# A change to a kernel

A Trainium2 kernel in raw Bass. Each change is traced through the code before it is run; then its result is given, and at the end why.

## The inputs

From the reference program:

~~~python
D_MODEL = 1024
BATCH = 1
SEQ = 512
DEPTH = 2
DEC_BATCH = 8
DEC_SEQ = 1
PAST_LEN = 1024
PAGE_SIZE = 128
N_MIXERS = 2
N_SWA_LAYERS = (DEPTH + 1) // 2
N_SSM_LAYERS = DEPTH // 2
HEAD_DIM = 64
N_HEADS = D_MODEL // HEAD_DIM
N_KV_HEADS = 4
GQA_GROUP = N_HEADS // N_KV_HEADS
WINDOW = 128
ATTN_BLOCK = WINDOW
CACHE_WIN = min(WINDOW, PAST_LEN)
PROMPT_WIN = min(WINDOW, SEQ)
SSM_GROUP = 16
N_SSM_GROUPS = D_MODEL // SSM_GROUP
SSM_STATE = 64
D_FF = 2816
CONV_W = 3
RMS_EPS = 1e-6
DT_MIN = 1e-3
DT_MAX = 1e-1
kernel_name = "swa_sink_s5_convffn_hybrid_step"
F32 = jnp.float32
~~~

The reference program's inputs, by name, type and shape:

~~~text
x_prompt: float32 [1, 512, 1024]
x_sample: float32 [8, 1, 1024]
cache_k: float32 [1, 8, 128, 4, 64]
cache_v: float32 [1, 8, 128, 4, 64]
state_ssm_re: float32 [1, 8, 64, 64]
state_ssm_im: float32 [1, 8, 64, 64]
state_conv: float32 [2, 8, 2, 5632]
norm_mix: float32 [2, 1024]
norm_ffn: float32 [2, 1024]
w_qkv: float32 [1, 1024, 1536]
w_o: float32 [1, 1024, 1024]
q_norm: float32 [1, 64]
k_norm: float32 [1, 64]
sinks: float32 [1, 16]
ssm_a_re: float32 [1, 64, 64]
ssm_a_im: float32 [1, 64, 64]
ssm_log_dt: float32 [1, 64]
ssm_b_re: float32 [1, 64, 64, 16]
ssm_b_im: float32 [1, 64, 64, 16]
ssm_c_re: float32 [1, 64, 16, 64]
ssm_c_im: float32 [1, 64, 16, 64]
ssm_d: float32 [1, 1024]
w_glu: float32 [1, 1024, 2048]
w_up: float32 [2, 1024, 5632]
conv_w: float32 [2, 3, 5632]
conv_b: float32 [2, 5632]
w_down: float32 [2, 2816, 1024]
~~~

## The kernel

This version passes the check below. Parts that the changes do not touch are left out, as marked.

~~~python
import math
from contextlib import ExitStack
import concourse.bass as bass
from concourse import mybir
ALU = mybir.AluOpType
ACT = mybir.ActivationFunctionType
AX = mybir.AxisListType
F32 = mybir.dt.float32
F32R = mybir.dt.float32r
BF16 = mybir.dt.bfloat16
P = 128
D, SEQ, NS = 1024, 512, 8
TOK = SEQ + NS
HALF = TOK // 2
KT = D // P
# ... lines 16 to 20 left out
GROUPS, GC, ST = 64, 16, 64
CH = 8
NC = SEQ // CH
GP = GROUPS // 2
JQ = 4
NJ = GP // JQ
# ... lines 27 to 30 left out
PI = math.pi
STAGES = [("qkv", "wqkv", 0, 12, KT), ("wo", "wo", 0, 8, KT)]
for _l in range(2):
    if _l:
        STAGES.append(("glu", "wglu", 0, 16, KT))
    for _h in range(2):
        STAGES.append((f"up{_l}{_h}", "wup", (_l * 2 + _h) * 2 * NPAIR, 2 * NPAIR, KT))
        STAGES.append((f"dn{_l}{_h}", "wdn", (_l * 2 + _h) * KT, KT, NPAIR))
# ... lines 39 to 54 left out
def trunk_program(nc, i, o):
    with ExitStack() as ctx:
        sems = {}
        def sem(name):
            if name not in sems:
                sems[name] = ctx.enter_context(nc.semaphore(name))
            return sems[name]
        cur = [(nc.sbuf_base + 63) // 64 * 64]
        def place(name, cols, dt=F32, at=None):
            size = (cols * (2 if dt == BF16 else 4) + 31) // 32 * 32
            off = cur[0] if at is None else at
            if at is None:
                cur[0] += size
            t = nc.alloc_sbuf_tensor_at(name, [P, cols], dt, offset=off)
            return t, off
        x, _ = place("x", KT * TOK)
        w_raw, w_hi, w_lo, w_end = [], [], [], []
        for b in range(2):
            for group, name, dt in ((w_raw, "w_raw", F32), (w_hi, "w_hi", F32R), (w_lo, "w_lo", F32R)):
                t, off = place(f"{name}{b}", NPAIR * P, dt)
                group.append(t)
                w_end.append(off + 4 * KT * P)
        hx_hi, HX = place("hx_hi", KT * TOK, F32R)
        hx_lo, _ = place("hx_lo", KT * TOK, F32R)
        hid_hi, D0 = place("hid_hi", NPAIR * TOK, F32R)
        hid_lo, _ = place("hid_lo", NPAIR * TOK, F32R)
        op_hi, _ = place("op_hi", KT * TOK, F32R, at=D0)
        op_lo, _ = place("op_lo", KT * TOK, F32R, at=D0 + 4 * KT * TOK)
        D1 = cur[0]
        XW = NC + NS + 1
        UW = NC + 2 * NS
        YW = NC + NS
        cur[0] += 4 * (GROUPS * UW + 2 * GP * XW)
        qkvT, _ = place("qkvT", 12 * TOK, at=D1)
        vtok, _ = place("vtok", NB * 256, at=D1 + 48 * TOK)
        vc, _ = place("vc", NS * 256, at=D1 + 48 * TOK + 4096)
        kc, _ = place("kc", NS * 256, at=D0 + 8 * KT * TOK)
        new_rows, _ = place("new_rows", 512, at=D0 + 8 * KT * TOK + 8192)
        probs = [place(f"probs{b}", NB * 256, at=HX + 4096 * b)[0] for b in range(6)]
        probsT = [place(f"probsT{b}", 7 * P, at=HX + 24576 + 3584 * b)[0] for b in range(2)]
        mask, _ = place("mask", 256, at=HX + 31744)
        ksT, _ = place("ksT", NS * 2 * P, at=D0 + 25088)
        s_st, _ = place("s_st", P, at=D0 + 20864)
        s_pr, _ = place("s_pr", P, at=D0 + 21376)
        s_pT, _ = place("s_pT", P, at=D0 + 21888)
        q_new, _ = place("q_new", 8 * NS, at=HX + 32768)
        qn_sq, _ = place("qn_sq", 8 * NS, at=D0 + 22400)
        kp = [place("kp0", TOK, at=D0 + 8 * KT * TOK + 10240)[0]]
        k_rms = [place(f"k_rms{b}", TOK, at=D0 + 16384 + 2080 * b)[0] for b in range(2)]
        qn_rms, _ = place("qn_rms", 8 * NS, at=D0 + 20544)
        up_row = [place(f"up_row{b}", UCOL, at=D1 + 2112 * b)[0] for b in range(2)]
        conv = [place(f"conv{b}", TOK, at=D1 + 4224 + 2112 * b)[0] for b in range(2)]
        silu_g, _ = place("silu_g", TOK, at=D1 + 8448)
        hid, _ = place("hid", TOK, at=D1 + 10560)
        toep, _ = place("toep", CH * GROUPS * GC, at=D0)
        recs = [place(f"recs{b}", JQ * 2 * P, at=D0 + 32768 + 4096 * b)[0] for b in range(2)]
        ROTS = 5
        rots = [[place(f"rot{b}_{r}", JQ * NC, at=D0 + 40960 + 2048 * b + 1024 * r if b < 2 else w_end[2 * b - 4 + r])[0]
                 for r in range(2)] for b in range(ROTS)]
        wst, _ = place("wst", GP * 2 * P, at=HX)
        yc = [place(f"yc{b}", CH * P, at=HX + 4 * CH * P * b)[0] for b in range(2)]
        u_in, _ = place("u_in", GROUPS * UW, at=D1)
        xst, _ = place("xst", GP * 2 * XW, at=D1 + 4 * GROUPS * UW)
        hg, _ = place("hg", KT * TOK, at=D1 + 4 * GROUPS * UW)
        z_hi, _ = place("z_hi", KT * TOK, F32R, at=D1)
        z_lo, _ = place("z_lo", KT * TOK, F32R, at=D1 + 4 * GROUPS * UW)
        glu_in = [place(f"glu_in{b}", TOK, at=D0 + 2112 * b)[0] for b in range(2)]
        glu_out, _ = place("glu_out", TOK, at=D0 + 4224)
        ones, _ = place("ones", P)
        head_mean, _ = place("head_mean", P)
        q_rms, _ = place("q_rms", 8 * 2 * NB)
        nq_rms, _ = place("nq_rms", 8 * 2 * NB)
        kq_gain, _ = place("kq_gain", 1)
        ident, _ = place("ident", P)
        ident16, _ = place("ident16", P, BF16)
        masks, _ = place("masks", 1024, BF16)
        gains, _ = place("gains", 4 * KT)
        qk_gain, _ = place("qk_gain", 2)
        dskip, _ = place("dskip", GROUPS)
        step_sel, _ = place("step_sel", CH)
        rstd_u, _ = place("rstd_u", UW)
        sink, _ = place("sink", HEADS)
        nsink, _ = place("nsink", HEADS)
        sink_row, _ = place("sink_row", 1)
        nsink_row, _ = place("nsink_row", 1)
        eps, _ = place("eps", 1)
        soft, _ = place("soft", 6 * 12)
        s_soft, _ = place("s_soft", 8)
        sq = [place(f"sq{b}", TOK)[0] for b in range(2)]
        sqs, SQS = place("sqs", TOK)
        kp.append(place("kp1", TOK, at=SQS)[0])
        rstd, _ = place("rstd", TOK)
        cw, _ = place("cw", 44 * 3)
        cb, _ = place("cb", 44)
        cbuf, _ = place("cbuf", 2 * 44 * NS)
        pre, _ = place("pre", 44 * NS)
        crow, _ = place("crow", 44 * 10)
        h0, _ = place("h0", 2 * GP * NS)
        ah0, _ = place("ah0", 2 * GP * NS)
        x_fin, _ = place("x_fin", 2 * GP)
        mag8, _ = place("mag8", GP)
        rec, REC = place("rec", JQ * 2 * P)
        ptmp, _ = place("ptmp", 2 * JQ * 64)
# ... lines 158 to 165 stand in the diff
        vtmp = [place(f"vtmp{b}", JQ * NC, at=REC + 2048 + 1024 * b)[0] for b in range(2)]
        sel_w = ptmp[:, 0:240]
        rstd2 = sq[0][:, 0:UW]
        resp_t = rstd[:, 0:512]
        decay = [sq[0][:, 0:JQ * NC], rstd[:, 0:JQ * NC]]
        zst = [place(f"zst{b}", 2 * JQ * NC, at=CC + 2048 * b)[0] for b in range(2)]
        prm, _ = place("prm", 16 * GP, at=D0 + 8192)
        braw, _ = place("braw", 2 * GP * GC, at=D0)
        btmp, _ = place("btmp", 2 * GP * GC, at=D0 + 4096)
        assert cur[0] <= nc.sbuf_usable_end, (cur[0], nc.sbuf_usable_end)
        ps = ctx.enter_context(nc.psum_tensor("ps", [P, 8, 512], F32))
        def scratch(name, shape):
            return nc.dram_tensor(name, shape, F32).ap()
        g_scr = scratch("g_scr", (NJ, P, JQ * 2 * P))
        c_scr = scratch("c_scr", (NJ, P, JQ * 2 * P))
        e_scr = scratch("e_scr", (NJ, P, 2 * JQ * NC))
# ... lines 182 to 196 left out
        sq_done, sqs_done = sem("sq_done"), sem("sqs_done")
# ... lines 198 to 201 left out
        ones_in, attn_in, late_in = sem("ones_in"), sem("attn_in"), sem("late_in")
# ... lines 203 to 207 left out
        def loop(eng, n, first, body):
            for k in range(first):
                body(k)
            with eng.Fori(first, n) as k:
# ... lines 212 to 218 stand in the diff
            return eng.dma_start(dst[:, CH * k:CH * (k + 1), NS:NS + NC],
                                 h3[:, CH * k:CH * (k + 1), s * NC:(s + 1) * NC])
        SPG = 5
# ... lines 222 to 227 left out
        def lowest(blk):
            return P if blk == 0 else 0
        def by_step(ap):
            return ap.rearrange("p (c s) -> p s c", s=CH)
# ... lines 232 to 234 left out
        def _(sp):
            def load_tile(stage, n, b):
# ... lines 237 to 243 left out
                src = i[w][bass.ds(at, 1)].rearrange("o p c -> (o p) c")
                sp.dma_start(w_raw[b][:, 0:kt * P], src).then_inc(w_in[b], 16)
# ... lines 246 to 251 left out
            def store(dst, src):
                sp.dma_start(dst, src).then_inc(out_done, 16)
# ... lines 254 to 282 left out
            sp.sem_inc(sem("attn_stored"), 1)
# ... lines 284 to 292 left out
            def conv_out(layer):
                sp.wait_ge(crow_done, 44 * (layer + 1))
                store(o["conv_rows"][layer], crow[:])
                store(o["conv_second"][layer], cbuf[:, 44 * NS:2 * 44 * NS])
            u3 = u_in[:].rearrange("p (g c) -> p g c", g=GROUPS)
            def u_tile(k):
                sp.wait_ge(sem(f"h_out{k % 2}"), 16 * (k // 2 + 1))
                for s in range(SPG):
                    gather(sp, k, s).then_inc(sem("u_in"), 16)
# ... lines 302 to 308 stand in the diff
            for k in range(KT):
                sp.wait_ge(sem("h_done"), k + 1)
                sp.dma_start(h_scr[k * P:(k + 1) * P, :], tiles(hg, k)).then_inc(sem(f"h_out{k % 2}"), 16)
# ... lines 312 to 315 left out
            def load_rots(j):
                if j >= ROTS:
                    sp.wait_ge(sem("x_done"), j - ROTS + 1)
                for r in range(2):
                    sp.dma_start(rots[j % ROTS][r][:], e_scr[j][:, r * JQ * NC:(r + 1) * JQ * NC]
                                 ).then_inc(sem(f"e_in{j % ROTS}"), 16)
            def load_recs(j):
                if j >= 2:
                    sp.wait_ge(sem("y_mm"), j - 1)
                sp.dma_start(recs[j % 2][:], c_scr[j]).then_inc(sem(f"c_in{j % 2}"), 16)
# ... lines 326 to 334 stand in the diff
            for h in range(2):
                sp.wait_ge(sem("rsb_full"), h + 1)
                sp.wait_ge(sem("toep_zeroed"), h + 1)
                for t in range(CH):
                    n, c = GC * (t + 1), CH * h + t
# ... lines 340 to 346 left out
            for j in range(2, NJ):
                load_recs(j)
                if j + 3 < NJ:
                    load_rots(j + 3)
            conv_out(0)
            sp.wait_ge(sem("x_fin_done"), NJ)
            sp.wait_ge(sem("v_used"), NJ)
# ... lines 354 to 368 left out
        def _(pool):
            pl = sem("pool_step")
            done = [0]
            def after(ins):
                done[0] += 1
                ins.then_inc(pl, 1)
                pool.wait_ge(pl, done[0])
            pool.dma_start(ones[:], i["ones"]).then_inc(ones_in, 16)
            for n, name in enumerate(("a_re", "a_im")):
                pool.dma_start(prm[:, n * GP:(n + 1) * GP], i[name]).then_inc(prm_in, 16)
            for e in range(2):
                pool.dma_start(prm[64 * e:64 * e + 64, 2 * GP:3 * GP],
                               i["log_dt"][e:e + 1, :].to_broadcast([64, GP])).then_inc(prm_in, 16)
            for n, name in enumerate(("b_re", "b_im")):
                pool.dma_start(braw[:, n * GP * GC:(n + 1) * GP * GC], i[name]).then_inc(prm_in, 16)
            for n, name in enumerate(("c_re", "c_im")):
                pool.dma_start(cc[:, n * GP * GC:(n + 1) * GP * GC], i[name]).then_inc(prm_in, 16)
            for n, name in enumerate(("h0_re", "h0_im")):
                pool.dma_start(h0[:, n * GP * NS:(n + 1) * GP * NS], i[name]).then_inc(prm_in, 16)
            for t, name in ((ident, "ident"), (qk_gain, "qk_gain"),
                            (ident16, "ident16"), (masks, "masks")):
                pool.dma_start(t[:], i[name]).then_inc(attn_in, 16)
            pool.dma_start(sink[:], i["sinks"].to_broadcast([P, HEADS])).then_inc(attn_in, 16)
# ... lines 392 to 395 left out
            for t, name in ((dskip, "dskip"), (step_sel, "step_sel")):
                pool.dma_start(t[:], i[name]).then_inc(late_in, 16)
            def pre_rows():
# ... lines 399 to 401 left out
                for r, out in ((0, c3[:, 0]), (1, p3)):
                    after(pool.tensor_tensor(out, c3[:, r], w3[:, :, r:r + 1].to_broadcast([P, 44, NS]),
                                             ALU.mult))
                after(pool.tensor_tensor(p3, p3, c3[:, 0], ALU.add))
                pool.sem_inc(sem("pre_done"), 1)
# ... lines 407 to 415 stand in the diff
                after(tt(o_re, t0, t1, ALU.add if conj else ALU.subtract))
# ... lines 417 to 487 stand in the diff
            pool.wait_ge(crow_done, 44)
            u3 = u_in[:].rearrange("p (g c) -> p g c", g=GROUPS)
            pool.memset(u3[:, :, 0:NS], 0.0)
            pool.memset(u3[:, :, NS + NC:UW], 0.0).then_inc(sem("u_zeroed"), 1)
            def u_tile(k):
                pool.wait_ge(sem(f"h_out{k % 2}"), 16 * (k // 2 + 1))
                for s in range(SPG, CH):
                    gather(pool, k, s).then_inc(sem("u_in_late"), 16)
                g = slice(CH * k, CH * (k + 1))
                pool.dma_start(u3[0:GC, g, 0:NS], h3[:, g, SEQ:TOK]).then_inc(sem("u_in_late"), 16)
                pool.dma_start(u3[P - GC:P, g, NS + NC:UW], h3[:, g, SEQ:TOK]).then_inc(sem("u_in_late"), 16)
            for k in range(KT - 1):
                u_tile(k)
            pool.wait_ge(units_done, BASE["glu"] + 2)
            for h in range(2):
# ... lines 503 to 517 stand in the diff
            pool.memset(x4[:, :, :, NS:NS + 1], 0.0)
            h4 = h0[:].rearrange("p (r q n) -> p r q n", r=2, q=GP)
            for ri in range(2):
                ins = pool.tensor_copy(x4[:, :, ri, 0:NS], h4[:, ri])
            ins.then_inc(sem("x_seeded"), 1)
            f3 = x_fin[:].rearrange("p (q r) -> p q r", r=2)
            for j in range(NJ):
                z = zst[j % 2][:].rearrange("p (r q c) -> p r q c", r=2, q=JQ)
                e = [t[:].rearrange("p (q c) -> p q c", q=JQ) for t in rots[j % ROTS]]
                t0 = ptmp[:, 0:JQ * 64].rearrange("p (q c) -> p q c", q=JQ)
                t1 = ptmp[:, JQ * 64:JQ * 128].rearrange("p (q c) -> p q c", q=JQ)
                out = x4[:, JQ * j:JQ * (j + 1), :, NS + 1:NS + 1 + NC]
                pool.wait_ge(sem("z_done"), j + 1)
                tt = pool.tensor_tensor
                tt(t0, z[:, 0], e[0], ALU.mult)
                after(tt(t1, z[:, 1], e[1], ALU.mult))
                after(tt(out[:, :, 0, :], t0, t1, ALU.subtract))
                tt(t0, z[:, 1], e[0], ALU.mult)
                after(tt(t1, z[:, 0], e[1], ALU.mult))
                tt(out[:, :, 1, :], t0, t1, ALU.add).then_inc(sem("x_done"), 1)
# ... lines 538 to 543 left out
        def _(act):
# ... lines 545 to 548 left out
            def norm_in(n, k, b, slots=2):
                if not (n == 0 and isinstance(k, int) and k < 2):
                    act.wait_ge(sqs_done, n * KT + k + 1 - slots)
                if n != 2:
                    act.activation(sq[b][:], tiles(x, k), ACT.Square).then_inc(sq_done, 1)
                if n in HX_NORM:
# ... lines 555 to 560 stand in the diff
                    act.activation(hg[:, bass.ds(k * TOK + SEQ, NS)], x[:, bass.ds(k * TOK + SEQ, NS)],
                                   ACT.Copy, scale=g).then_inc(sem("h_done"), 1)
                    act.activation(sq[b][:], tiles(x, k), ACT.Square).then_inc(sq_done, 1)
# ... lines 564 to 618 left out
            def prepare(it, b, u):
# ... lines 620 to 623 left out
                elif u == 1:
# ... lines 625 to 630 left out
                elif u == 3:
# ... lines 632 to 635 left out
                elif u >= 4:
# ... lines 637 to 641 left out
                    elif u in (6, 7):
                        keys_turned(u - 6)
                    elif u == 9:
# ... lines 645 to 654 left out
            def attn_exp(a):
                act.wait_ge(sem("maxed"), a + 1)
                low, s, r = soft_of(a)
                for blk in range(NB):
                    v = probs[a % 6][:, blk * 256 + lowest(blk):blk * 256 + 256]
                    act.activation(v, v, ACT.Exp, bias=low[:, blk:blk + 1], scale=-1.0,
                                   accum_out=s[:, blk:blk + 1])
# ... lines 662 to 714 left out
            def ffn(layer, half):
# ... lines 716 to 737 left out
                if layer == 0 and half == 0:
                    act.wait_ge(sem("attn_stored"), 1)
# ... lines 740 to 753 left out
            def responses_out(h):
                act.wait_ge(sem("resp_done"), 4 * h + 4)
# ... lines 756 to 758 left out
            def decays(j):
# ... lines 760 to 764 left out
                act.activation(decay[b].rearrange("p (q c) -> p q c", q=JQ)[:, :, 1:NC],
                               mag8[:, JQ * j:JQ * (j + 1)].rearrange("p (q o) -> p q o", o=1).to_broadcast(
                                   [P, JQ, NC - 1]), ACT.Copy).then_inc(sem("decay_made"), 1)
# ... lines 768 to 808 left out
        def _(dve):
            dv = sem("dve_step")
            done = [0]
            def after(ins):
                done[0] += 1
                ins.then_inc(dv, 1)
                dve.wait_ge(dv, done[0])
# ... lines 816 to 877 left out
            a_re, a_im, dt = pk[0], pk[1], pk[2]
# ... lines 879 to 884 left out
            def cmul(out, a_r, a_i, src, n):
                s4 = src[:].rearrange("p (r q c) -> p r q c", r=2, q=GP)
                o4 = out[:].rearrange("p (r q c) -> p r q c", r=2, q=GP)
                t4 = btmp[:, 0:2 * GP * n].rearrange("p (r q c) -> p r q c", r=2, q=GP)
                tt(t4[:, 0], s4[:, 0], a_r, ALU.mult)
                after(tt(t4[:, 1], s4[:, 1], a_i, ALU.mult))
                after(tt(o4[:, 0], t4[:, 0], t4[:, 1], ALU.subtract))
                tt(t4[:, 0], s4[:, 1], a_r, ALU.mult)
                after(tt(t4[:, 1], s4[:, 0], a_i, ALU.mult))
                after(tt(o4[:, 1], t4[:, 0], t4[:, 1], ALU.add))
            def angles():
                dve.wait_ge(prm_in, 160)
                dve.wait_ge(sem("prm_act"), 1)
                tt(pk[3], a_re, dt, ALU.mult).then_inc(sem("prm_dve"), 1)
# ... lines 899 to 1001 left out
            def masked(j, half):
                dve.wait_ge(sem(f"scored{half}"), j + 1)
                for e in range(2):
                    a = 2 * j + e
                    for blk in (2 * half, 2 * half + 1):
                        lo, c0 = lowest(blk), (blk % 2) * 256
                        n = 8 * j + 2 * blk + e
                        h = a_head(a)
                        ins = dve.tensor_tensor_reduce(
                            probs[a % 6][:, blk * 256 + lo:blk * 256 + 256],
                            ps[:, 2 * e + half, c0 + lo:c0 + 256], mask[:, lo:256],
                            nq_rms[:, n:n + 1], nsink[:, h:h + 1], ALU.add, ALU.min,
                            soft_of(a)[0][:, blk:blk + 1])
                    if half:
                        ins.then_inc(sem("maxed"), 1)
                    elif e == 1:
                        ins.then_inc(sem("first_taken"), 1)
            def weights(a):
# ... lines 1020 to 1023 left out
                for blk in range(NB):
                    v = probs[a % 6][:, blk * 256 + lowest(blk):blk * 256 + 256]
                    ins = ts(v, v, r[:, blk:blk + 1], None, ALU.mult)
# ... lines 1027 to 1080 left out
            def residual(name, n=None):
# ... lines 1082 to 1085 left out
                def work(it, b, u):
                    if n is not None:
# ... lines 1088 to 1090 left out
            def ffn(layer, half):
                hb = (2 * layer + half) * NPAIR
                if half == 0:
                    dve.wait_ge(sem("pre_done"), layer + 1)
                    if layer == 0:
                        dve.wait_ge(sem("attn_stored"), 1)
# ... lines 1097 to 1111 left out
                def work(it, b, u):
                    t = 2 * it + b + 22 * half
# ... lines 1114 to 1126 left out
                    else:
                        dve.wait_ge(silu_done, hb + it + 1)
                        dve.wait_ge(conv_done, n + 1)
                        if not (hb == 0 and isinstance(it, int) and it == 0):
                            dve.wait_ge(hid_ready, hb + it)
# ... lines 1132 to 1142 stand in the diff
                tt(v, v, rstd_u[:].rearrange("p (o c) -> p o c", o=1).to_broadcast([P, CH, UW]),
                   ALU.mult).then_inc(sem("u_ready"), 1)
            def weights_out(j):
                dve.wait_ge(sem("g_turned"), j + 1)
                dve.tensor_copy(wst[:, j * 1024 + 512:(j + 1) * 1024],
                                ps[:, turn_bank(j) + 1, :]).then_inc(sem("wst_dve"), 1)
            def responses_out(h):
                dve.wait_ge(sem("resp_turned"), h + 1)
# ... lines 1151 to 1165 stand in the diff
                    dve.wait_ge(sd_done, 3)
                    dve.reciprocal(rstd_u[:], rstd2).then_inc(rstd_done, 1)
                    dve.wait_ge(rstd_done, 3)
# ... lines 1169 to 1179 stand in the diff
                dve.wait_ge(sem("x_fin_done"), j + 1)
                c0 = j * TOK
                in_steps = "p (c b s) -> p b s c"
                tt(z_lo[:, c0:c0 + SEQ].rearrange(in_steps, b=2, s=CH // 2), turned,
                   z_hi[:, c0:c0 + SEQ].bitcast(F32).rearrange(in_steps, b=2, s=CH // 2), ALU.subtract)
                tt(z_lo[:, c0 + SEQ:c0 + TOK], ps[:, 6, 0:NS],
                   z_hi[:, c0 + SEQ:c0 + TOK].bitcast(F32), ALU.subtract).then_inc(op_ready, 1)
            a4 = ah0[:].rearrange("p (r q n) -> p r q n", r=2, q=GP)
            for j in range(NJ):
                b = j % 2
                v = [ps[:, 2 * b + ri, 0:288].rearrange("p (q c) -> p q c", q=JQ) for ri in range(2)]
# ... lines 1191 to 1195 left out
                tt(vt[0], v[0][:, :, 0:NC], e[0], ALU.mult)
                after(tt(vt[1], v[1][:, :, 0:NC], e[1], ALU.mult))
                after(tt(vr[0], vt[0], vt[1], ALU.add))
                tt(vt[0], v[1][:, :, 0:NC], e[0], ALU.mult)
                after(tt(vt[1], v[0][:, :, 0:NC], e[1], ALU.mult))
                after(tt(vr[1], vt[0], vt[1], ALU.subtract))
                for ri in range(2):
# ... lines 1203 to 1213 stand in the diff
                ins.then_inc(sem("z_done"), 1)
# ... lines 1215 to 1227 stand in the diff
                dve.wait_ge(units_done, u + 3)
                if b == 0:
                    dve.tensor_copy(halves(glu_in[0][:]), acc(0)).then_inc(evac, 1)
# ... lines 1231 to 1242 left out
        def _(pe):
# ... lines 1244 to 1260 left out
            def step_stat():
                pe.wait_ge(sqs_done, KT * 3)
                pe.wait_ge(sem("sel_made"), 1)
                for c0 in (0, NS + NC):
                    pe.matmul(ps[:, 0, c0:c0 + NS], ones[:], sqs[:, SEQ:TOK], start=True, stop=True)
                for t in range(CH):
                    at = (CH - 1 - t) * GC
                    ins = pe.matmul(ps[:, 0, NS:NS + NC], sel_w[:, at:at + P], by_step(sqs[:, 0:SEQ])[:, t],
                                    start=(t == 0), stop=(t == CH - 1))
# ... lines 1270 to 1297 left out
            def query_stat(t):
# ... lines 1299 to 1304 left out
                for blk in range(NB):
                    c0 = (t % 4) * 8 + 2 * blk
                    ins = pe.matmul(ps[:, bank, c0:c0 + 2], s[:, blk * P:(blk + 1) * P],
                              head_mean[:].rearrange("p (e c) -> p e c", e=2)[:, :, 0], start=True, stop=True)
                ins.then_inc(sem("qk_stat"), 1)
            def qt(t, c0, n, e=None):
                rows = slice(0, P) if e is None else slice(64 * e, 64 * e + 64)
                return qkvT[rows, t * TOK + c0:t * TOK + c0 + n]
            def values_turn():
# ... lines 1314 to 1316 left out
                for blk in range(NB):
                    for v in range(2):
                        c0 = (blk % 2) * 256 + v * P
                        ins = pe.transpose(ps[:, 6 + blk // 2, c0:c0 + P], qt(10 + v, blk * P, P), ident[:])
                ins.then_inc(sem("v_turned"), 1)
            def rows_turn():
                pe.wait_ge(sem("qk_normed"), 2)
                for v in range(4):
                    ins = pe.transpose(ps[0:NS, 6, v * P:(v + 1) * P], qt((10, 11, 8, 9)[v], SEQ, NS), ident[:])
                ins.then_inc(sem("rows_turned"), 1)
            def keys_turn(r):
# ... lines 1328 to 1332 left out
                for m in range(8):
                    c0 = (8 * r + m) * P
                    ins = pe.transpose(ps[:, 4 + m // 4, (m % 4) * P:(m % 4) * P + P], kc[:, c0:c0 + P], ident[:])
                ins.then_inc(sem("ks_turned"), 1)
            for u in range(12):
# ... lines 1338 to 1341 left out
                elif u in (2, 3):
                    key_stat(u - 2)
                elif u == 4:
                    values_turn()
                elif u >= 5:
# ... lines 1347 to 1351 left out
            def scores(j, half):
# ... lines 1353 to 1360 left out
                for blk in (2 * half, 2 * half + 1):
# ... lines 1362 to 1364 left out
                    for e in range(2):
                        r = slice(64 * e, 64 * e + 64)
                        ins = pe.matmul(ps[:, 2 * e + half, c1 - w:c1],
                                        qkvT[r, (4 * p + g) * TOK + blk * P:(4 * p + g) * TOK + (blk + 1) * P],
                                        kp[p][r, k0 * P:k0 * P + w], start=True, stop=True)
                ins.then_inc(sem(f"scored{half}"), 1)
# ... lines 1371 to 1382 left out
            for n in range(NS):
                for p in range(2):
                    for e in range(2):
                        r = slice(64 * e, 64 * e + 64)
# ... lines 1387 to 1390 left out
            def sample_turn(r):
                if r == 0:
                    pe.wait_ge(sem("s_st_done"), 1)
                    pe.transpose(ps[:, 7, P:2 * P], s_st[:], ident[:]).then_inc(sem("s_turned"), 1)
                else:
                    pe.wait_ge(sem("s_pr_done"), 1)
                    pe.transpose(ps[:, 7, 2 * P:3 * P], s_pr[:], ident[:]).then_inc(sem("s_pturned"), 1)
# ... lines 1398 to 1411 left out
            def turn(a):
# ... lines 1413 to 1415 left out
                elif a >= 2:
                    pe.wait_ge(sem("pT_odd"), a // 2)
                for blk in range(NB):
                    for prev in ((0,) if blk == 0 else (1, 0)):
                        slot = 2 * blk - prev
                        c0 = blk * 256 + (0 if prev else P)
                        ins = pe.transpose(ps[:, 4 + slot // 4, (slot % 4) * P:(slot % 4) * P + P],
                                           probs[a % 6][:, c0:c0 + P], ident[:])
                ins.then_inc(sem("p_turned"), 1)
            def pv(j):
# ... lines 1426 to 1430 left out
                for blk in range(NB):
                    for prev in ((0,) if blk == 0 else (1, 0)):
                        slot = 2 * blk - prev
                        for e in range(2):
                            v0 = (blk - prev) * 256 + (2 * p + e) * HD
                            ins = pe.matmul(ps[64 * e:64 * e + 64, out_bank(j), blk * P:(blk + 1) * P],
                                            vtok[:, v0:v0 + HD], probsT[e][:, slot * P:(slot + 1) * P],
                                            start=(prev == 1 or blk == 0), stop=(prev == 0))
# ... lines 1439 to 1463 left out
            def turn_tables(j):
# ... lines 1465 to 1470 left out
                for q in range(JQ):
                    for ri in range(2):
                        m = 2 * q + ri
                        ins = pe.transpose(ps[:, turn_bank(j) + m // 4, (m % 4) * P:(m % 4) * P + P],
                                           g4[:, q, ri, :], ident[:])
                ins.then_inc(sem("g_turned"), 1)
            def responses(j):
                g4 = tables(j)
                if j == 0:
                    pe.wait_ge(sem("g_in"), 16 * NJ)
                pe.wait_ge(sem("ccd_done"), j + 1)
                if j == 4:
                    pe.wait_ge(sem("resp_out"), 1)
                for ri in range(2):
                    for q in range(JQ):
                        ins = pe.matmul(ps[32 * q:32 * q + 32, 6, (j % 4) * P:(j % 4) * P + P],
                                        ccd_view(j)[:, q, ri].rearrange("p e c -> p (e c)"), g4[:, q, ri, :],
                                        start=(ri == 0), stop=(ri == 1), skip_group_check=True)
                ins.then_inc(sem("resp_done"), 1)
            def turn_responses(h):
                pe.wait_ge(sem("resp_out"), h + 1)
                if h == 1:
                    pe.wait_ge(sem("rsb_full"), 1)
                for m in range(4):
# ... lines 1495 to 1504 stand in the diff
                    pe.wait_ge(sem("v_used"), j - 1)
                for q in range(JQ):
                    gp = JQ * j + q
                    for ri in range(2):
                        for e in range(2):
                            g = 2 * gp + e
                            c0 = (gp * 2 + ri) * P + 64 * e
                            ins = pe.matmul(ps[64 * e:64 * e + 64, 2 * (j % 2) + ri, q * 72:(q + 1) * 72],
                                            wst[:, c0:c0 + 64], u_in[:, g * UW + NS:(g + 1) * UW],
                                            start=True, stop=True)
                ins.then_inc(sem("v_done"), 1)
            def outputs(j):
                if j == 0:
                    pe.wait_ge(sem("toep_in0"), 16 * CH)
                if j == NJ // 2:
                    pe.wait_ge(sem("toep_in1"), 16 * CH)
# ... lines 1521 to 1523 left out
                t3 = toep[:].rearrange("p (h t g c) -> p h t g c", h=2, t=CH, c=GC)
                def y_out(q, e):
                    return ps[0:YW, 4 + e, q * P:(q + 1) * P]
                for q in range(JQ):
                    for e in range(2):
                        g = 2 * (JQ * j + q) + e
                        pe.matmul(y_out(q, e), u_in[:, g * UW:g * UW + YW], t3[:, g // 32, :, g % 32, :],
# ... lines 1531 to 1535 left out
                for q in range(JQ):
                    for ri in range(2):
                        c0 = ((JQ * j + q) * 2 + ri) * XW
                        for e in range(2):
                            r = slice(64 * e, 64 * e + 64)
                            ins = pe.matmul(y_out(q, e), xst[r, c0:c0 + YW], c5[r, q, ri, :], start=False,
                                            stop=(ri == 1), skip_group_check=True)
                ins.then_inc(sem("y_mm"), 1)
            def turn_outputs(j):
# ... lines 1545 to 1547 left out
                for t in range(CH):
                    ins = pe.transpose(ps[:, 6 + t // 4, (t % 4) * YW:(t % 4 + 1) * YW],
                                       yc[j % 2][0:YW, t * P:(t + 1) * P], ident[0:YW, 0:YW])
                ins.then_inc(sem("z_turned"), 1)
            for j in range(NJ):
# ... lines 1553 to 1562 left out
            for j in range(NJ + 3):
                if 2 <= j < NJ:
# ... lines 1565 to 1567 left out
                if 2 <= j < NJ + 2:
# ... lines 1569 to 1574 left out
def kernel(**inputs):
# ... lines 1576 to 1596 left out
    d["ident"] = np.eye(P, dtype=f)
# ... lines 1598 to 1606 left out
    d["dskip"] = np.tile(a["ssm_d"][0].reshape(GROUPS, GC).T, (CH, 1))
    d["step_sel"] = np.kron(np.eye(CH), np.ones((GC, 1))).astype(f)
# ... lines 1609 to 1612 left out
    d["a_re"] = a["ssm_a_re"][0].reshape(GP, P).T
    d["a_im"] = a["ssm_a_im"][0].reshape(GP, P).T
    d["log_dt"] = a["ssm_log_dt"][0].reshape(GP, 2).T
    for n in ("re", "im"):
        d["b_" + n] = a["ssm_b_" + n][0].reshape(GP, P, GC).transpose(1, 0, 2).reshape(P, GP * GC)
        d["c_" + n] = a["ssm_c_" + n][0].reshape(GP, 2, GC, ST).transpose(1, 3, 0, 2).reshape(P, GP * GC)
# ... lines 1619 to 1626 left out
    arrays, ins, res = {}, {}, {}
# ... lines 1628 to 1630 left out
        ins[name] = nc.dram_tensor(f"in_{name}", v.shape, _mybir.dt.from_np(v.dtype), kind="ExternalInput").ap()
    for name, shape in outs.items():
        res[name] = nc.dram_tensor(f"out_{name}", shape, _mybir.dt.from_np(f), kind="ExternalOutput").ap()
# ... lines 1634 to 1647 left out
~~~

## The check

Each version is built for the chip and then run in the instruction-level simulator with its race detector on. The run must end, and the outputs must be finite and agree with the reference within bounds. A version can fail by a data race, a semaphore race, a deadlock, NaN or inf, wrong values, a read of memory that it has not written, or a refusal by the build. The simulator fills memory that was never written with NaN and refuses most reads of bytes that still belong to an earlier tile.

## Change 1, to the kernel above

~~~diff
--- before.py
+++ after.py
@@ -158,8 +158,10 @@
         bb, BB = place("bb", 2 * GP * GC)
         cc, CC = place("cc", 2 * GP * GC)
         NL = 9
-        pw, _ = place("pw", NL * 2 * 2 * GP)
-        ccd, _ = place("ccd", 4 * JQ * 2 * 2 * GC, at=BB)
+        pw, PW = place("pw", NL * 2 * 2 * GP)
+        ccd = [place(f"ccd{h}", 4 * JQ * 2 * 2 * GC, at=(BB, PW)[h])[0] for h in range(2)]
+        recd = [rec, place("rec1", JQ * 2 * P, at=D1 + 12672 + 16384)[0]]
+        e_all, _ = place("e_all", 2 * GP * NC, at=D1 + 12672)
         rsb = [sq[1], sqs]
         skip_d = [place(f"skip_d{h}", GROUPS * GC // 2, at=(REC, CC + 2048)[h])[0] for h in range(2)]
         vrot = [place(f"vrot{b}", JQ * NC, at=REC + 1024 * b)[0] for b in range(2)]
@@ -212,7 +214,7 @@
                 body(k)
         def ccd_view(j):
             n = JQ * 2 * 2 * GC
-            return ccd[:, (j % 4) * n:(j % 4 + 1) * n].rearrange("p (q r e c) -> p q r e c", q=JQ, r=2, e=2)
+            return ccd[j // 4][:, (j % 4) * n:(j % 4 + 1) * n].rearrange("p (q r e c) -> p q r e c", q=JQ, r=2, e=2)
         h3 = h_scr.rearrange("(g c) t -> c g t", c=GC)
         def gather(eng, k, s):
             dst = u_in[GC * s:GC * (s + 1), :].rearrange("p (g c) -> p g c", g=GROUPS)
@@ -302,7 +304,8 @@
             load_unit("dn01", 0)
             load_unit("dn01", 1)
             sp.wait_ge(units_done, BASE["dn01"] + 2)
-            sp.wait_ge(sem("g_out"), 16 * NJ)
+            for b in range(2):
+                sp.wait_ge(sem(f"g_out{b}"), 16 * NJ // 2)
             for j in range(NJ):
                 sp.dma_start(wst[:, j * 1024:(j + 1) * 1024], g_scr[j]).then_inc(sem("g_in"), 16)
             sp.wait_ge(sem("u_zeroed"), 1)
@@ -326,9 +329,9 @@
             u_tile(KT - 1)
             sp.wait_ge(units_done, BASE["glu"] + 2)
             load_unit("glu", 1)
-            sp.wait_ge(sem("c_out"), 16 * NJ)
             for b in range(2):
-                sp.wait_ge(sem(f"e_out{b}"), 16 * NJ // 2)
+                sp.wait_ge(sem(f"c_out{b}"), 16 * NJ // 2)
+            sp.wait_ge(sem("e_out"), 32)
             load_rots(0)
             load_rots(1)
             load_recs(0)
@@ -407,9 +410,12 @@
             pool.wait_ge(conv_in, 48)
             pre_rows()
             pool.wait_ge(sem("bb_done"), 1)
-            def cmul(o_re, o_im, a_re, a_im, b_re, b_im, n, conj=False):
-                t0 = ptmp[:, 0:JQ * n].rearrange("p (q n) -> p q n", q=JQ)
-                t1 = ptmp[:, JQ * 64:JQ * (64 + n)].rearrange("p (q n) -> p q n", q=JQ)
+            def cmul(o_re, o_im, a_re, a_im, b_re, b_im, conj=False, temps=None):
+                if temps is None:
+                    n = a_re.shape[2]
+                    temps = [ptmp[:, h * JQ * 64:h * JQ * 64 + JQ * n].rearrange("p (q n) -> p q n", q=JQ)
+                             for h in range(2)]
+                t0, t1 = temps
                 tt = pool.tensor_tensor
                 tt(t0, a_re, b_re, ALU.mult)
                 after(tt(t1, a_im, b_im, ALU.mult))
@@ -417,71 +423,77 @@
                 tt(t0, a_im, b_re, ALU.mult)
                 after(tt(t1, a_re, b_im, ALU.mult))
                 after(tt(o_im, t0, t1, ALU.subtract if conj else ALU.add))
-            def power(level, kind, j, n):
+            def power(level, kind, n, j=None):
                 res = []
                 for ri in range(2):
-                    at = ((level * 2 + ri) * 2 + kind) * GP + j * JQ
-                    res.append(pw[:, at:at + JQ].rearrange("p (q o) -> p q o", o=1).to_broadcast([P, JQ, n]))
+                    at, m = ((level * 2 + ri) * 2 + kind) * GP, GP
+                    if j is not None:
+                        at, m = at + j * JQ, JQ
+                    res.append(pw[:, at:at + m].rearrange("p (q o) -> p q o", o=1).to_broadcast([P, m, n]))
                 return res
-            r5 = rec[:].rearrange("p (q r s c) -> p q r s c", q=JQ, r=2, s=CH)
-            r4 = rec[:].rearrange("p (q r n) -> p q r n", q=JQ, r=2)
-            def seed(src, s, j):
+            def seed(dst, src, s, j):
                 for ri in range(2):
                     at = ri * GP * GC + j * JQ * GC
-                    ins = pool.tensor_copy(r5[:, :, ri, s, :],
+                    ins = pool.tensor_copy(dst[:].rearrange("p (q r s c) -> p q r s c", q=JQ, r=2, s=CH)[:, :, ri, s, :],
                                            src[:, at:at + JQ * GC].rearrange("p (q c) -> p q c", q=JQ))
                 after(ins)
-            def blk(ri, s, n):
-                return r4[:, :, ri, s * GC:(s + n) * GC]
+            def grow(t, lev, dst, src, n, j, conj=False):
+                r4 = t[:].rearrange("p (q r n) -> p q r n", q=JQ, r=2)
+                o, a = slice(dst * GC, (dst + n) * GC), slice(src * GC, (src + n) * GC)
+                pr, pi = power(lev, 0, n * GC, j)
+                cmul(r4[:, :, 0, o], r4[:, :, 1, o], r4[:, :, 0, a], r4[:, :, 1, a], pr, pi, conj)
             pool.wait_ge(op_ready, 9)
+            pool.wait_ge(sem("attn_stored"), 1)
             for j in range(NJ):
-                if j >= 1:
-                    pool.wait_ge(sem("g_out"), 16 * j)
-                seed(bb, CH - 1, j)
+                if j >= 2:
+                    pool.wait_ge(sem(f"g_out{j % 2}"), 16 * (j // 2))
+                t = recd[j % 2]
+                seed(t, bb, CH - 1, j)
                 for lev, dst, src, n in ((0, 6, 7, 1), (1, 4, 6, 2), (2, 0, 4, 4)):
-                    pr, pi = power(lev, 0, j, n * GC)
-                    cmul(blk(0, dst, n), blk(1, dst, n), blk(0, src, n), blk(1, src, n), pr, pi, n * GC)
-                pool.dma_start(g_scr[j], rec[:]).then_inc(sem("g_out"), 16)
+                    grow(t, lev, dst, src, n, j)
+                pool.dma_start(g_scr[j], t[:]).then_inc(sem(f"g_out{j % 2}"), 16)
             for j in range(NJ):
-                pool.wait_ge(sem("g_out"), 16 * NJ) if j == 0 else pool.wait_ge(sem("c_out"), 16 * j)
-                seed(cc, 0, j)
-                pr, pi = power(0, 0, j, GC)
-                cmul(blk(0, 1, 1), blk(1, 1, 1), blk(0, 0, 1), blk(1, 0, 1), pr, pi, GC, True)
+                if j >= 2:
+                    pool.wait_ge(sem(f"c_out{j % 2}"), 16 * (j // 2))
+                else:
+                    pool.wait_ge(sem(f"g_out{j}"), 16 * NJ // 2)
+                t = recd[j % 2]
+                seed(t, cc, 0, j)
+                grow(t, 0, 1, 0, 1, j, True)
+                r5 = t[:].rearrange("p (q r s c) -> p q r s c", q=JQ, r=2, s=CH)
                 for ri in range(2):
                     ins = pool.tensor_copy(r5[:, :, ri, 0, :], r5[:, :, ri, 1, :])
                 after(ins)
                 for lev, dst, src, n in ((0, 1, 0, 1), (1, 2, 0, 2), (2, 4, 0, 4)):
-                    pr, pi = power(lev, 0, j, n * GC)
-                    cmul(blk(0, dst, n), blk(1, dst, n), blk(0, src, n), blk(1, src, n), pr, pi,
-                         n * GC, True)
-                pool.dma_start(c_scr[j], rec[:]).then_inc(sem("c_out"), 16)
-            pool.wait_ge(sem("c_out"), 16 * NJ)
-            for j in range(NJ):
-                if j >= 2:
-                    pool.wait_ge(sem(f"e_out{j % 2}"), 16 * (j // 2))
-                e_t = rec[:, j % 2 * 2 * JQ * NC:(j % 2 + 1) * 2 * JQ * NC]
-                e4 = e_t.rearrange("p (r q c) -> p r q c", r=2, q=JQ)
-                for ri, v in enumerate(power(3, 1, j, 1)):
-                    ins = pool.tensor_copy(e4[:, ri, :, 0:1], v)
-                after(ins)
-                for lev in range(6):
-                    n = 1 << lev
-                    pr, pi = power(3 + lev, 1, j, n)
-                    cmul(e4[:, 0, :, n:2 * n], e4[:, 1, :, n:2 * n], e4[:, 0, :, 0:n],
-                         e4[:, 1, :, 0:n], pr, pi, n)
-                pool.dma_start(e_scr[j], e_t).then_inc(sem(f"e_out{j % 2}"), 16)
+                    grow(t, lev, dst, src, n, j, True)
+                pool.dma_start(c_scr[j], t[:]).then_inc(sem(f"c_out{j % 2}"), 16)
+            e4 = e_all[:].rearrange("p (r q c) -> p r q c", r=2, q=GP)
+            for ri, v in enumerate(power(3, 1, 1)):
+                ins = pool.tensor_copy(e4[:, ri, :, 0:1], v)
+            after(ins)
+            for b in range(2):
+                pool.wait_ge(sem(f"c_out{b}"), 16 * NJ // 2)
+            for lev in range(6):
+                n = 1 << lev
+                pr, pi = power(3 + lev, 1, n)
+                cmul(e4[:, 0, :, n:2 * n], e4[:, 1, :, n:2 * n], e4[:, 0, :, 0:n], e4[:, 1, :, 0:n], pr, pi,
+                     temps=[t[:, 0:GP * n].rearrange("p (q n) -> p q n", q=GP) for t in recd])
+            for ri in range(2):
+                pool.dma_start(e_scr.rearrange("j p (r n) -> r p j n", r=2)[ri],
+                               e_all[:, ri * GP * NC:(ri + 1) * GP * NC].rearrange("p (j n) -> p j n", j=NJ)
+                               ).then_inc(sem("e_out"), 16)
             def block_diagonals(j):
                 d = ccd_view(j)
-                if j >= 4:
-                    pool.wait_ge(sem("resp_done"), j - 3)
                 c4 = cc[:].rearrange("p (r q c) -> p q r c", r=2, q=GP)
                 for e in range(2):
                     r = slice(64 * e, 64 * e + 64)
                     after(pool.tensor_copy(d[r, :, :, e, :], c4[r, JQ * j:JQ * (j + 1)]))
                 pool.sem_inc(sem("ccd_done"), 1)
-            after(pool.memset(ccd[:], 0.0))
-            for j in range(4):
+            for h in range(2):
+                after(pool.memset(ccd[h][:], 0.0))
+            for j in range(NJ):
                 block_diagonals(j)
+            pool.wait_ge(sem("e_out"), 32)
             after(pool.memset(sel_w, 0.0))
             pool.memset(sel_w[:, 112:112 + GC], 1.0 / D).then_inc(sem("sel_made"), 1)
             pool.wait_ge(hid_ready, 2 * NPAIR)
@@ -503,15 +515,13 @@
                 pool.memset(toep[:, h * CH * 512:(h + 1) * CH * 512], 0.0).then_inc(sem("toep_zeroed"), 1)
                 if h == 0:
                     u_tile(KT - 1)
-                    for j in range(4, NJ):
-                        block_diagonals(j)
             x4 = xst[:].rearrange("p (q r c) -> p q r c", q=GP, r=2)
             for b in range(2):
                 pool.wait_ge(sem(f"h_out{b}"), 8 * KT)
             pool.wait_ge(sem("rstd_u_done"), 1)
             pool.wait_ge(sem("u_in"), 16 * SPG * KT)
             pool.wait_ge(sem("u_in_late"), 16 * (CH + 2 - SPG) * KT)
-            for k in range(KT // 2, KT):
+            for k in (3, 4):
                 v = u3[:, CH * k:CH * (k + 1), :]
                 pool.tensor_tensor(v, v, rstd_u[:].rearrange("p (o c) -> p o c", o=1).to_broadcast([P, CH, UW]),
                                    ALU.mult).then_inc(sem("u_ready_late"), 1)
@@ -555,6 +565,7 @@
                     act.activation(tiles(hx_hi, k), tiles(x, k), ACT.Copy,
                                    scale=gains[:, bass.ds(n * KT + k, 1)]).then_inc(hx_hi_done, 1)
                 if n == 2:
+                    act.wait_ge(sem("e_out"), 32)
                     g = gains[:, bass.ds(n * KT + k, 1)]
                     act.activation(hg[:, bass.ds(k * TOK, SEQ)].rearrange("p (s c) -> p s c", s=CH),
                                    by_step(x[:, bass.ds(k * TOK, SEQ)]), ACT.Copy, scale=g)
@@ -1132,11 +1143,19 @@
                         tt(hid[:], silu_g[:], c[:], ALU.mult).then_inc(hid_prod, 1)
                 stage(f"up{layer}{half}", take, work)
                 hid_lo_of(NPAIR - 1)
+                if (layer, half) == (0, 1):
+                    dve.wait_ge(late_in, 32)
+                    dve.wait_ge(sem("ccd_done"), NJ)
+                    for h in range(2):
+                        g = slice(h * GROUPS // 2, (h + 1) * GROUPS // 2)
+                        after(tt(skip_d[h][:].rearrange("p (g c) -> p g c", c=GC),
+                                 dskip[:, g].rearrange("p (g o) -> p g o", o=1).to_broadcast([P, GROUPS // 2, GC]),
+                                 ident[:, P - GC:P].rearrange("p (o c) -> p o c", o=1).to_broadcast(
+                                     [P, GROUPS // 2, GC]), ALU.mult))
                 residual(f"dn{layer}{half}", 2 if (layer, half) == (0, 1) else None)
             residual("wo", 1)
             ffn(0, 0)
             ffn(0, 1)
-            dve.wait_ge(late_in, 32)
             u3 = u_in[:].rearrange("p (g c) -> p g c", g=GROUPS)
             def scale_u(k):
                 v = u3[:, CH * k:CH * (k + 1), :]
@@ -1151,15 +1170,6 @@
                 if h == 1:
                     dve.wait_ge(stat_done, 3)
                 tt(rsb[h][:, 0:512], ps[:, 7, :], skip_d[h][:], ALU.add).then_inc(sem("rsb_full"), 1)
-            def skip(h):
-                g = slice(h * GROUPS // 2, (h + 1) * GROUPS // 2)
-                after(tt(skip_d[h][:].rearrange("p (g c) -> p g c", c=GC),
-                         dskip[:, g].rearrange("p (g o) -> p g o", o=1).to_broadcast([P, GROUPS // 2, GC]),
-                         ident[:, P - GC:P].rearrange("p (o c) -> p o c", o=1).to_broadcast([P, GROUPS // 2, GC]),
-                         ALU.mult))
-            for b in range(2):
-                dve.wait_ge(sem(f"e_out{b}"), 16 * NJ // 2)
-            skip(0)
             for j in range(BOTH):
                 weights_out(j)
                 if j == 2:
@@ -1169,11 +1179,12 @@
                     dve.sem_inc(sem("rstd_u_done"), 1)
                     dve.memset(decay[0].rearrange("p (q c) -> p q c", q=JQ)[:, :, 0:1], 0.0
                                ).then_inc(sem("decay_zeroed"), 1)
+                if j == 3:
+                    dve.wait_ge(sem("u_in"), 16 * SPG * KT)
+                    dve.wait_ge(sem("u_in_late"), 16 * (CH + 2 - SPG) * KT)
+                    scale_u(0)
                 if j == 4:
                     responses_out(0)
-            dve.wait_ge(sem("u_in"), 16 * SPG * KT)
-            dve.wait_ge(sem("u_in_late"), 16 * (CH + 2 - SPG) * KT)
-            scale_u(0)
             scale_u(1)
             def z_part(j):
                 dve.wait_ge(sem("z_hi"), j + 1)
@@ -1203,11 +1214,11 @@
                     ins = tt(a4[:, ri, JQ * j:JQ * (j + 1), :], v[ri][:, :, NC:NC + NS],
                              a4[:, ri, JQ * j:JQ * (j + 1), :], ALU.add)
                 ins.then_inc(sem("v_used"), 1)
+                if j >= 3:
+                    z_part(j - 3)
                 if j >= 2:
                     dve.wait_ge(sem("x_done"), j - 1)
                 dve.wait_ge(sem("decay_made"), j + 1)
-                if j == 0:
-                    dve.wait_ge(sem("ccd_done"), NJ)
                 for ri in range(2):
                     ins = dve.tensor_tensor_scan(zst[b][:, ri * JQ * NC:(ri + 1) * JQ * NC], decay[b],
                                                  vrot[ri][:], 0.0, ALU.mult, ALU.add)
@@ -1215,13 +1226,11 @@
                 dve.wait_ge(sem("z_done"), j + 1)
                 if j == 0:
                     scale_u(2)
-                    skip(1)
                     responses_out(1)
                     dve.memset(decay[1].rearrange("p (q c) -> p q c", q=JQ)[:, :, 0:1], 0.0
                                ).then_inc(sem("decay_zeroed"), 1)
-                    scale_u(3)
-                if j >= 3:
-                    z_part(j - 3)
+                elif j < 4:
+                    scale_u(j + 4)
             for j in range(NJ - 3, NJ):
                 z_part(j)
             def glu(it, b, u):
@@ -1495,10 +1504,10 @@
                     ins = pe.transpose(ps[:, 7, m * P:(m + 1) * P], resp_t[:, m * P:(m + 1) * P], ident[:])
                 ins.then_inc(sem("resp_turned"), 1)
             def states_in(j):
-                if j < KT // 2:
-                    pe.wait_ge(sem("u_ready"), j + 1)
+                if j in (3, 4):
+                    pe.wait_ge(sem("u_ready_late"), j - 2)
                 else:
-                    pe.wait_ge(sem("u_ready_late"), j + 1 - KT // 2)
+                    pe.wait_ge(sem("u_ready"), j + 1 if j < 3 else j - 1)
                 pe.wait_ge(sem("wst_act"), 1 if j == 0 else NJ)
                 pe.wait_ge(sem("wst_dve"), 1 if j == 0 else BOTH)
                 if j >= 2:
~~~

### Trace

1. The diff in order.
 - Placement: `ccd` becomes two buffers at BB and PW. `recd` pairs `rec` with `rec1` at D1+29056. `e_all` sits at D1+12672.
 - `ccd_view` picks `ccd[j // 4]`.
 - SP waits: `g_out{b}`, `c_out{b}`, and one `e_out` to 32.
 - Pool table code: `cmul`, `power`, `seed` and `grow` are rewritten, and a wait on `attn_stored` is added. The e tables are built once for all 32 pairs. All eight block diagonals are made early.
 - Pool scales k = 3, 4 only.
 - ACT waits `e_out` in norm 2.
 - DVE: `skip_d` is made before dn01, `scale_u(0)` moves to j == 3, `z_part` moves up, and `scale_u(5..7)` are added.
 - PE: `states_in` waits are renumbered.

2. Bytes. `e_all` is 2·32·64·4 = 16384 B, so D1+12672 to D1+29056. `rec1` is 4·2·128·4 = 4096 B, up to D1+33152. The D1 block holds 64·80·4 + 64·73·4 = 39168 B, so both fit, and `cur` does not grow. `ccd[1]` is 4096 B inside `pw`'s 4608 B. All offsets are multiples of 32.

3. Who else owns those D1 bytes? `qkvT` ends at D1+24960, `vtok` at D1+29056, `vc` at D1+37248. FFN scratch ends with `hid` at D1+10560+2080 = 12640, below 12672, so FFN and tables can run together. The attention readers are guarded by `pool.wait_ge(op_ready, 9)` and the new `pool.wait_ge(sem("attn_stored"), 1)`. The same semaphore releases ACT and DVE to overwrite `qkvT` at D1 in `ffn(0, 0)`. What precedes its increment, and which DVE work makes `op_ready` reach 9, is in left-out lines. This remains an unproved edge, chiefly for `vtok` and `vc`.

4. Later owners of the bytes. `u_in` covers D1 to D1+20480. Pool zeroes its margins only after its own `pool.wait_ge(sem("e_out"), 32)`, and SP gathers after `u_zeroed`. `hg` starts at D1+20480; ACT writes it after `act.wait_ge(sem("e_out"), 32)`. The last use of `rec1` as a temporary precedes the e DMAs on Pool, with `after` on the final `o_im`. `xst` and `z_lo` come later still.

5. Table rings. In the g loop, j=0 and 1 have no wait; j=2 waits `g_out0` ≥ 16, j=3 `g_out1` ≥ 16, j=7 `g_out1` ≥ 48. Each semaphore ends at 64, which is `16 * NJ // 2`. Each has one DMA outstanding, so the sharing hazard the Trainium skill describes under DMA completion counts does not arise. The c loop waits `g_out{j}` ≥ 64 for j<2, then `c_out{j % 2}` the same way.

6. The e build. The seed writes `e_all` from `pw`, then both `c_out` reach 64 before `recd` serves as temporaries. The largest temporary is 32·32 = 1024 elements, exactly one record. Levels 3 to 8 are within NL = 9. `power(..., n)` without j returns [P, 32, n], matching `e4[:, 0, :, n:2 * n]`. Old slot j held (r, q, c); the new DRAM view `"j p (r n) -> r p j n"` receives `"p (j n)"` with n = 256, the same order. Two DMAs raise `e_out` to 32, and every waiter asks for the full 32.

7. `grow` against the old calls: dst 6, src 7, n 1 gives slices 96:112 and 112:128, and `a_re.shape[2]` is 16. At n=4 the temporary is 4·64 elements, half of `ptmp`. The `conj` flag is passed in all c calls. Operands stay in SBUF, legal for Pool.

8. Does `ccd` destroy live data? `bb` is last read by the g seeds and `pw` by the last e level, both earlier on Pool with waits. DVE's parameter work runs before `op_ready`. `cc` is not overwritten until `skip_d[1]` at CC+2048, which follows `dve.wait_ge(sem("ccd_done"), NJ)`. That same wait orders `skip_d[0]` at REC behind all uses of `rec`, replacing the removed `e_out` waits. `late_in` moves with it.

9. Could that DVE wait hang? Pool up to `ccd_done` 8 needs `bb_done`, `op_ready`, `attn_stored` and its own DMAs; `hid_ready` 2·NPAIR is asked only afterwards. None needs dn01. Closed.

10. Lifetime of `skip_d`. `responses_out(0)` reads REC at j == 4 of the first loop, before `vrot` is written. `responses_out(1)` reads CC+2048 at j == 0; `zst[1]` is first written at j = 1. `zst[0]` covers only CC to CC+2048, and the removed j == 0 wait is already met.

11. u scaling. DVE order is 0, 1, 2, 5, 6, 7, so `u_ready` is 1 to 6. PE asks 1, 2, 3 for j = 0..2 and 4, 5, 6 for j = 5..7; `u_ready_late` is asked 1 and 2 for j = 3, 4. Every block is scaled once by its named owner, and `states_in(j)` reads groups 8j to 8j+7.

12. Does `scale_u(0)` at j == 3 block its own source? It needs SP's and Pool's gathers, which depend on `h_done`, `u_zeroed` and `units_done` at `BASE["glu"] + 2`. DVE's glu loop waits `u + 3` for unit u, so that value reads as all units before glu, all behind DVE by then. `rstd_u` is ready at j == 2.

13. `z_part(j - 3)` ahead of the scan. At j = 3, z tile 0 needs `x_done` 1, hence `z_done` 1; DVE has given 3. Even a PE that did `outputs(1)` first needs only `z_done` 2. At j = 7, tile 4 needs far less than the 7 given. `states_in(5)` has its scaled block from DVE j = 1. ACT's order between `decays` and `z_hi` is left out; a `decays` two ahead of DVE would close a cycle, though no printed line shows one.

14. Weighing. No printed line produces a fault. The riskiest new access is Pool's write of `e_all` and `rec1` over attention's buffers, closed by `pool.wait_ge(sem("attn_stored"), 1)` with `op_ready` 9 as far as lines show; next is the earlier `z_part`. The forecast is a pass, the residual risk being a race at D1 or a hang through ACT's unseen order.

Verdict before the run: it passes the check (chance of passing: 77 in 100).

### Result

The version passed the check. It also gave the right result on a Trainium2 chip.

## Why change 1 passed

A near version failed with a data race:

~~~text
RaceCondition: Single-core race (core 0)
WRITE(hg_110) without proper synchronization with prior op READ(e_all_158) that updates e_out to 16, but this WRITE only waited on e_out >= 0. The prior op is SDMA packets on SWDGE queue 0 (qPoolDynamic) engines 0,1,2,3,4,5,6,7,8,9,10,11,12,13,14,15 (#45 on engine 0).
Prior Instruction I-1455 :  PL DMACopy wait:S[pool_step]>=276 out=[dt.float32@e_scr_set:[[512, 128], [65536, 8], [1, 256]]] in=[dt.float32@e_all_158_set:[[4096, 128], [256, 8], [1, 256]]] queue=qPoolDynamic mode=Copy oob_is_err=True cce_op=AluOpType.bypass single_packet=False ant_dge_precooked=False  update:S[e_out]+=16
[cut]
~~~

From that version to this one:

~~~diff
--- before.py
+++ after.py
@@ -566,4 +566,5 @@
                                    scale=gains[:, bass.ds(n * KT + k, 1)]).then_inc(hx_hi_done, 1)
                 if n == 2:
+                    act.wait_ge(sem("e_out"), 32)
                     g = gains[:, bass.ds(n * KT + k, 1)]
                     act.activation(hg[:, bass.ds(k * TOK, SEQ)].rearrange("p (s c) -> p s c", s=CH),
~~~

`e_all` lies at D1+12672 and is 16384 bytes long, so it ends at D1+29056. `hg` starts at `D1 + 4 * GROUPS * UW` = D1+20480. They share 8576 bytes, and `hg` also covers all of `rec1`, D1+29056 to D1+33152. Pool fills `e_all` and sends it out by two DMAs; ACT later writes `hg` in norm 2. The line that keeps this right is `act.wait_ge(sem("e_out"), 32)`. It asks for both DMAs' full counts. It covers `rec1` too, since Pool's last use of it as a temporary is waited for before those DMAs are issued.

The near version differs only by that line. Its message names the pair: the write of `hg_110` against the read of `e_all_158` by I-1455, the DMA into `e_scr`, with the writer having "only waited on e_out >= 0". The message says that this read "updates e_out to 16", so I-1455 is the first of the two DMAs, `ri` = 0; its half of `e_all` ends at D1+20864, 384 bytes into `hg`.

In the kernel before the change, the e tables were built in `rec`, which `hg` does not share, so ACT needed no such wait.

The rule comes from the Trainium skill's DMA page: data has landed only at a completion semaphore's full increment, and the same wait covers a source about to be overwritten. The chip run also gave the right result.

The trace in hindsight. The forecast was right. Step 4 decided it: it placed `hg` at D1+20480 inside the new tables and closed that with ACT's `e_out` wait. Step 14 ranked the attention buffers first and did not list this overlap as the riskiest, yet the near version broke there.

Step 13 is false where it says tile 4 "needs far less than the 7 given": tile 4 needs at least `x_done` 5, hence `z_done` 5, and 6 if PE does the next outputs first.

Steps 3 and 13 rested on left-out lines, and step 12 on a reading of `units_done`. The result settles those doubts: no race at D1 and no hang in this program.

To carry over. When a buffer moves into bytes that a later stage reuses, list every tile placed over its range, and check that each later writer waits for the full count of the DMAs that read it, or for a signal sent after such a wait, as SP's gathers wait for `u_zeroed` here.
